# A change to a kernel

A Trainium2 kernel in raw Bass. Each change is traced through the code before it is run; then its result is given, and at the end why.

## The inputs

From the reference program:

~~~python
D_MODEL = 2048
BATCH = 1
SEQ = 256
DEPTH = 2
HEAD_DIM = 128
EPS = 1e-6
DN_QK_HEADS = 8
DN_V_HEADS = 16
DN_DK = 128
DN_DV = 128
DN_CONV = 4
DN_CHUNK = 64
SW_HEADS = 8
SW_PATTERNS = ((128, 1), (512, 4), (2048, 16))
SW_GROUPS = 3
SW_BLOCK = 128
ROPE_THETA = 500000.0
ROPE_DIM = HEAD_DIM // 4
SC_WIDTH = 3072
SC_CONV = 3
A_Q = DN_QK_HEADS * DN_DK
A_K = DN_QK_HEADS * DN_DK
A_V = DN_V_HEADS * DN_DV
A_Z = A_V
B_Q = SW_GROUPS * SW_HEADS * HEAD_DIM
B_K = SW_HEADS * HEAD_DIM
B_V = SW_HEADS * HEAD_DIM
B_Z = B_V
HYB_IN = A_Q + A_K + A_V + A_Z + 2 * DN_V_HEADS + B_Q + B_K + B_V + B_Z
HYB_MIX = A_V + B_V
N_EVEN = (DEPTH + 1) // 2
N_ODD = DEPTH // 2
DEPTH_2 = 1
SSM_WIDTH = D_MODEL // 2
SSM_GROUP = 16
SSM_GROUPS = SSM_WIDTH // SSM_GROUP
SSM_STATE = 64
DT_MIN = 0.001
DT_MAX = 0.1
ATTN_HEADS = 8
ATTN_WIDTH = ATTN_HEADS * HEAD_DIM
MOBA_BLOCK = 256
MOBA_TOPK = 3
Q_BLOCK = 128
REL_BUCKETS = 32
REL_MAX_DIST = 128
D_FF = 4 * D_MODEL
N_MOD = 6
NEG_INF = -1e30
def setup_inputs(seed=0):
    out = dict(first_inputs(seed))
    for name, value in second_inputs(seed + 1).items():
        if name != "x":
            out[name + "_2"] = value
    return out
def setup_inputs(seed=0):
    import zlib
    import numpy as np
    out = dict(_drawn_inputs(seed))
    spreads = {}
    factors = {'rel_bias_2': 3.609,
     'norm_mix_g_2': 8.0,
     'ssm_a_re_2': 64.0,
     'ssm_a_im_2': 64.0,
     'ssm_log_dt_2': 64.0,
     'ssm_b_re_2': 64.0,
     'ssm_b_im_2': 64.0,
     'ssm_c_re_2': 64.0,
     'ssm_c_im_2': 64.0,
     'w_glu_2': 2.712,
     'b_glu_2': 61.92,
     'norm_mlp_g_2': 6.132,
     'norm_final_g_2': 7.811}
    for name, (base, spread) in spreads.items():
        noise = np.random.default_rng([zlib.crc32(name.encode()), seed]).standard_normal(out[name].shape)
        drawn = base * np.exp(spread * noise) if base else spread * noise
        out[name] = __import__('jax').numpy.asarray(drawn.astype(out[name].dtype))
    for name, factor in factors.items():
        out[name] = (out[name] * factor).astype(out[name].dtype)
    return out
~~~

## The kernel

This version passes the check below. Parts that the changes do not touch are left out, as marked.

~~~python
import math
import numpy as np
import concourse.bass as bass
from concourse import mybir
P = 128
T = 256
D = 2048
KC = D // P
EPS = 1e-6
NEG = -1e30
F32 = mybir.dt.float32
F32R = mybir.dt.float32r
# ... lines 13 to 16 left out
V_HEADS = 16
# ... lines 18 to 26 left out
SLAB_N = 4
SLAB = SLAB_K * SLAB_N * P
# ... lines 29 to 34 stand in the diff
N_HYB = QK_HEADS * HYB_GROUPS_PER_HEAD
OUT_A_K, OUT_B_K = 16, 8
# ... lines 37 to 46 left out
CONST_WIDTHS = [
    ("ident", 128), ("upper", 128), ("ones", 128),
# ... lines 49 to 55 stand in the diff
    at, out = 0, {}
    for name, w in widths:
# ... lines 58 to 68 left out
def program(nc, stack, ins, out_d):
    base0 = 16512
    top = [base0]
    named = [0]
    def place(name, shape, dt=F32):
        n = 4
        for s in shape[1:]:
            n *= s
        n = (n + 31) // 32 * 32
        t = nc.alloc_sbuf_tensor_at(name, list(shape), dt, offset=top[0])
        top[0] += n
        assert top[0] <= 229368, (name, top[0])
        return t
# ... lines 82 to 85 left out
    xs = place("xs", [P, KC, 2 * T], F32R)
# ... lines 87 to 94 left out
    rn = place("rn", [P, 8])
    mhalf = place("mhalf", [P, 8])
    dnh = place("dnh", [P, 8])
    hid_at = top[0]
# ... lines 99 to 115 left out
    ident, upper, ones = C("ident"), C("upper"), C("ones")
    top[0] = arena + 16384
# ... lines 118 to 120 left out
    top[0] = arena
    hyc = place("hyc", [P, HYC_N])
    def H(name):
        at, w = HYC[name]
        return hyc[:, at:at + w]
    cb = place("cb", [P, 4, 4 + T])
    qkv = place("qkv", [P, 4, T])
# ... lines 128 to 132 left out
    gB = place("gB", [P, 4, P])
    eg = place("eg", [P, 2, P])
# ... lines 135 to 141 stand in the diff
    Xm = place("Xm", [P, 4, 64])
    vn0 = place("vn0", [P, 2, P])
# ... lines 144 to 147 left out
    gsel = place("gsel", [P, 4])
    gcum = place("gcum", [P, V_HEADS, 2])
    gnat = place("gnat", [P, V_HEADS, 2])
    ngcum = place("ngcum", [P, V_HEADS, 2])
    beta = place("beta", [P, V_HEADS, 2])
    bhalf = place("bhalf", [P, V_HEADS, 2])
    bexp = place("bexp", [P, V_HEADS, 2])
# ... lines 155 to 161 stand in the diff
    vnat = place("vnat", [P, T])
    bzs = place("bzs", [P, T])
    bth = place("bth", [P, T])
    yb = place("yb", [P, T])
# ... lines 166 to 174 stand in the diff
    uu = place("uu", [P, 4, T])
    pc = place("pc", [P, 4, 2 + T])
    yv = place("yv", [P, 4, T])
    sth = place("sth", [P, 4, T])
    sc_end = top[0]
    top[0] = x_at - 4 * (4 * SLAB + 512)
    ada_at = top[0]
# ... lines 182 to 184 left out
    top[0] = arena2
# ... lines 186 to 203 left out
    top[0] = hid_at
# ... lines 205 to 211 left out
    top[0] = hid_at + 24 * 2 * T * 4
# ... lines 213 to 225 left out
    top[0] = second
# ... lines 227 to 229 left out
    top[0] = hid_at + 24 * 2 * T * 4
# ... lines 231 to 240 left out
    top[0] = toep_at
    ATT_BUFS = ((qvs, mSb, mPT, mvn, my, msm), (place("qvs1", [P, 2, T]), place("mSb1", [P, 384]),
                place("mPT1", [P, 384]), place("mvn1", [P, T]), place("my1", [P, T]), place("msm1", [P, 8])))
    top[0] = second
# ... lines 245 to 249 left out
    def sem(name):
        return stack.enter_context(nc.semaphore(name))
    G = [stack.enter_context(nc.psum_tensor(f"gemm{n}", [P, 512], F32)) for n in range(4)]
    ps0, ps1, ps2, ps3 = [stack.enter_context(nc.psum_tensor(f"side{n}", [P, 512], F32)) for n in range(4)]
# ... lines 254 to 265 left out
    norm_sq, norm_sum, norm_var, norm_rn, norm_bc = (sem("norm_" + n) for n in ("sq", "sum", "var", "rn", "bc"))
    norm_y, norm_hi, xs_ready = sem("norm_y"), sem("norm_hi"), sem("xs_ready")
    dve_step, act_step, pool_step = sem("dve_step"), sem("act_step"), sem("pool_step")
    setup = sem("setup")
    Z = {}
    def S(name):
        if name not in Z:
            Z[name] = sem(name)
        return Z[name]
    def wait_lo(eng, q, slot):
        wait(eng, lo_ready[slot], q + 1)
    def walk(q0, nslabs, split, hook=None, slot0=0, pool=POOL_REST, after=None):
        for sl in range(nslabs):
            nxt = sl + AHEAD
            split(q0 + nxt // RING, nxt % RING, pool if after is None or nxt < nslabs else after)
            if hook is not None:
                hook(slot0 + 2 * sl)
                hook(slot0 + 2 * sl + 1)
    Q_OUTA = N_HYB * 2
# ... lines 285 to 301 left out
    G_MRG = G_QKV + 2
    G_WO = G_MRG + 12
# ... lines 304 to 315 stand in the diff
    ADA_2 = {2 * m: m for m in range(8)}
    ADA_3 = {3 * (m // 2) + m % 2: m for m in range(8)}
# ... lines 318 to 326 left out
    def four(ap):
        return ap.unsqueeze(1).to_broadcast([P, 4, ap.shape[1]])
    block = stack.enter_context(nc.Block())
    @block.sync
    def _(sp):
# ... lines 332 to 341 left out
        sp.dma_start(wab_at[:], ins["wab"]).then_inc(loads["hyb"], 16)
# ... lines 343 to 390 left out
    def _(pe):
        mm = nc.tensor.matmul
        def group(g, q0, nslabs, rhs, ready, hook=None, slot0=0):
            for sl in range(nslabs):
# ... lines 395 to 398 left out
                for n in range(SLAB_N):
                    if sl == 0:
                        wait(pe, bank_freed, 4 * g + n - 3)
                    for k in range(SLAB_K):
# ... lines 403 to 406 left out
                        mm(G[n][:, :], wh[:, slot, at:at + P], xk, start=first, stop=False,
                           skip_group_check=True)
                        op = mm(G[n][:, T:2 * T], wl[:, slot, at:at + P], xk[:, 0:T], start=False, stop=last,
                                skip_group_check=True)
# ... lines 411 to 423 left out
        def norm(n):
            wait(pe, norm_sq, SQ_BEFORE[n] + 4)
            for j in range(4):
                for c in range(2):
                    op = mm(ps0[:, c:c + 1], norm_bufs[n][0][:, j, c * P:(c + 1) * P], ones[:, 0:1],
                            start=(j == 0 and c == 0), stop=(j == 3), skip_group_check=True)
# ... lines 430 to 454 stand in the diff
                pe.wait_ge(S("d_sq"), it + 1)
                for a in range(2):
                    for c in range(2):
                        op = mm(ps0[:, 2 * a + c:2 * a + c + 1], sqq[:, a, c * P:(c + 1) * P], ones[:, 0:1],
                                start=True, stop=True)
                op.then_inc(S("p_norm"), 1)
# ... lines 461 to 477 stand in the diff
                pe.wait_ge(S("a_eg"), it + 1)
                for c in range(2):
                    nc.tensor.transpose(ps0[:, c * P:(c + 1) * P], qkv[:, 1, c * P:(c + 1) * P], ident)
                for j in range(4):
                    op = nc.tensor.transpose(ps1[:, j * P:(j + 1) * P],
                                             qkv[:, 2 + j // 2, (j % 2) * P:(j % 2 + 1) * P], ident)
                op.then_inc(S("p_nat"), 1)
            elif s == 4:
                pe.wait_ge(S("d_A"), it + 1)
                for j in range(4):
                    op = nc.tensor.transpose(ps2[:, j * P:(j + 1) * P], gB[:, j, :], ident)
                op.then_inc(S("p_AT"), 1)
            elif s < 23:
                lv, part = (s - 5) // 3 + 1, (s - 5) % 3
                b = 1 << lv
                if part == 0:
# ... lines 494 to 499 stand in the diff
                    op.then_inc(S("p_X"), 1)
                elif part == 1:
# ... lines 502 to 504 left out
                    for j in range(4):
                        op = mm(ps0[:, 256 + j * 64:256 + (j + 1) * 64], Em[:, j, :], Xm[:, j, :], start=True, stop=True)
# ... lines 507 to 539 left out
            elif s == 27:
                pe.wait_ge(S("a_o"), it + 1)
                for j in range(4):
                    op = mm(ps2[:, j:j + 1], sqo[:, j, :], ones[:, 0:1], start=True, stop=True)
                op.then_inc(S("p_osum"), 1)
# ... lines 545 to 576 stand in the diff
                pe.wait_ge(S("b_p"), it + 1)
                for j in range(3):
                    op = nc.tensor.transpose(ps3[:, j * P:(j + 1) * P], Pb[:, j * P:(j + 1) * P], ident)
                op.then_inc(S("bp_pt"), 1)
            elif k == 7:
                pe.wait_ge(S("b_pt"), it + 1)
                mm(ps3[:, 0:T], vnat[:, 0:P], PT[:, 0:T], start=True, stop=False, skip_group_check=True)
                mm(ps3[:, P:T], vnat[:, P:T], PT[:, T:T + P], start=False, stop=True,
                   skip_group_check=True).then_inc(S("bp_o"), 1)
        def heads(it):
            def hook(slot):
                if slot in DELTA_AT:
                    delta(DELTA_AT[slot], it)
                if slot in ATTN_AT:
                    attn(ATTN_AT[slot], it)
            return hook
# ... lines 593 to 595 left out
        for gi in range(3):
            group(gi, 2 * gi, 8, xs_of, xs_wait(0), lambda slot: gates(GATE_PE.get(slot)), 16 * gi)
# ... lines 598 to 606 left out
        for gi in range(3):
# ... lines 608 to 635 left out
        def ssm(j):
            def hook(slot):
# ... lines 638 to 664 left out
        mm(ps0[0:8, :], rel_sb[:, :], L("onehot")[0:32, :], start=True, stop=True).then_inc(S("tp_set"), 1)
# ... lines 666 to 668 left out
        for n in range(4):
            if n >= 1:
                pe.wait_ge(S("t_set"), n + 1)
            mm(ps0[:, :], L("flip"), toep[:, 2 * n:2 * n + 2, :], start=True, stop=True).then_inc(S("tp_set"), 1)
# ... lines 673 to 723 left out
    def _(act):
        A = nc.scalar.activation
        steps = [0]
        def link(op):
            steps[0] += 1
            op.then_inc(act_step, 1)
            act.wait_ge(act_step, steps[0])
# ... lines 731 to 733 left out
        def split(q, slot, _):
# ... lines 735 to 737 left out
            A(wh[:, slot, :], raw[:, slot, :], ACT.Copy).then_inc(hi_ready, 1)
        def evac(g, q_end):
            for n in range(SLAB_N):
# ... lines 741 to 745 left out
                A(tmp[:, n, :], G[n][:, T:2 * T], ACT.Copy).then_inc(tmp_ready, 1)
        def norm(n, m=None):
# ... lines 748 to 753 left out
            for q in range(4):
                act.wait_ge(norm_y, 4 * m + q + 1)
                o = xs[:, 4 * q:4 * q + 4, 0:T]
                if shift_of(n) is None:
                    A(o, y[:, :, :], ACT.Copy).then_inc(norm_hi, 1)
# ... lines 759 to 763 left out
        for slot in range(AHEAD):
            split(0, slot, POOL_ALL)
        norm(0, 0)
# ... lines 767 to 783 stand in the diff
            if slot == 26:
                act.wait_ge(S("d_conv"), h + 1)
                A(th[:, :, :], qkv[:, :, :], ACT.Tanh, scale=0.5).then_inc(S("a_tanh"), 1)
            elif slot == 30:
                act.wait_ge(S("d_silu"), h + 1)
                A(sqq[:, 0:2, :], qkv[:, 0:2, :], ACT.Square).then_inc(S("d_sq"), 1)
        def delta(s, it):
# ... lines 791 to 802 left out
            elif s == 3:
                act.wait_ge(S("p_nat"), it + 1)
                for j in range(4):
                    v, c = j // 2, j % 2
                    A(kb[:, j, :], ps0[:, c * P:(c + 1) * P], ACT.Copy, scale=bexp[:, 2 * it + v, c:c + 1])
                    A(rhsv[:, j, :], ps1[:, j * P:(j + 1) * P], ACT.Copy, scale=bhalf[:, 2 * it + v, c:c + 1])
# ... lines 809 to 814 stand in the diff
                A(Em[:, :, :], ps1[:, :], ACT.Copy).then_inc(S("a_E"), 1)
            elif s == 23:
                act.wait_ge(S("p_v0"), it + 1)
                A(vn0[:, :, :], ps2[:, 0:2 * P], ACT.Copy)
                A(wTn[:, :, :], ps2[:, 2 * P:4 * P], ACT.Copy, scale=-1.0).then_inc(S("a_v0"), 1)
            elif s == 26:
                act.wait_ge(S("p_o"), it + 1)
                A(osb[:, :, :], ps1[:, :], ACT.Copy)
                A(sqo[:, :, :], ps1[:, :], ACT.Square).then_inc(S("a_o"), 1)
            elif s == 28:
                act.wait_ge(S("ya"), it + 1)
                A(hid[:, bass.ds(2 * it, 2), 0:T], yh[:, :, :].rearrange("p j i -> p (j i)"), ACT.Copy
                  ).then_inc(S("ya_hi"), 1)
        def attn(k, it):
# ... lines 829 to 838 stand in the diff
                  accum_out=smx[:, 3:4]).then_inc(S("ba_e"), 1)
            elif k == 6:
                act.wait_ge(S("bp_pt"), it + 1)
                A(PT[:, :], ps3[:, 0:384], ACT.Copy).then_inc(S("b_pt"), 1)
            elif k == 7:
                act.wait_ge(S("yb"), it + 1)
                A(hid[:, 16 + it, 0:T], yb[:, :], ACT.Copy).then_inc(S("yb_hi"), 1)
        def heads(it):
            def hook(slot):
                if slot in DELTA_AT:
                    delta(DELTA_AT[slot], it)
                if slot in ATTN_AT:
                    attn(ATTN_AT[slot], it)
# ... lines 852 to 858 stand in the diff
            conv(slot, 0)
        def both(h):
            before = heads(h - 1)
            def hook(slot):
                before(slot)
                conv(slot, h)
            return hook
        hyb(0, first_head)
# ... lines 867 to 873 stand in the diff
                act.dma_start(x[:], ins["x"]).then_inc(loads["xback"], 16)
            evac(G_OUTA + gi, Q_OUTA + 2 * gi + 2)
        with act.Fori(0, 4) as i:
            walk(Q_OUTB + i, 4, split)
# ... lines 878 to 880 left out
        with act.Fori(0, N_SC_ITER) as j:
# ... lines 882 to 887 left out
            A(hid[:, bass.ds(4 * j, 4), 0:T], yv[:, :, :], ACT.Copy).then_inc(S("sc_hi"), 1)
# ... lines 889 to 906 left out
        def ssm(j):
            def hook(slot):
                if slot == 0:
                    A(bs[:, 0, :], bb1[:, bass.ds(j * P, P)], ACT.Copy)
                    A(bs[:, 1, :], bb2[:, bass.ds(j * P, P)], ACT.Copy).then_inc(S("m_bs"), 1)
# ... lines 912 to 918 left out
        with act.Fori(0, SSM_CHUNKS) as j:
# ... lines 920 to 926 left out
            A(hid2[:, 16 + j, 0:T], uT[:, j, :], ACT.Copy).then_inc(S("m_hi"), 1)
        for i in range(2):
# ... lines 929 to 935 left out
            A(hid2[:, 4 * i:4 * i + 4, 0:T], uT[:, 4 * i:4 * i + 4, :], ACT.Copy).then_inc(S("glu_hi"), 1)
# ... lines 937 to 955 left out
        with act.Fori(0, B_HEADS // 2) as pair:
            for s in range(2):
                h, qv = 2 * pair + s, ATT_BUFS[s][0]
                A(qv[:, 0, :], att[:, 3 * h, :], ACT.Copy, scale=DK_SCALE)
                A(qv[:, 1, :], att[:, 3 * h + 2, :], ACT.Copy).then_inc(S("t_qv"), 1)
# ... lines 961 to 968 left out
            for s in range(2):
                h, pt = 2 * pair + s, ATT_BUFS[s][2]
                act.wait_ge(S("tp_pt"), h + 1)
                A(pt[:, :], ATT_BANKS[s][2][:, 0:384], ACT.Copy).then_inc(S("t_pt"), 1)
            for s in range(2):
                h, yh_ = 2 * pair + s, ATT_BUFS[s][4]
                act.wait_ge(S("t_y"), h + 1)
                A(hid2[:, 8 + h, 0:T], yh_[:, :], ACT.Copy).then_inc(S("t_hi"), 1)
        with act.Fori(0, 4) as i:
# ... lines 978 to 989 left out
            A(hid2[:, bass.ds(16 + 4 * i, 4), 0:T], macc[:, :, :], ACT.Copy).then_inc(S("mrg_hi"), 1)
# ... lines 991 to 994 left out
        with act.Fori(0, FF_QUARTERS) as c:
            with act.Fori(0, 4) as i:
# ... lines 997 to 999 left out
                A(hid2[:, bass.ds(4 * i, 4), 0:T], mt[:, :, :], ACT.Copy).then_inc(S("ff_hi"), 1)
# ... lines 1001 to 1004 left out
    def _(pool):
        def split(q, slot, mine):
# ... lines 1007 to 1011 left out
            nc.gpsimd.tensor_tensor(wl[:, slot, :], raw[:, slot, :], wh[:, slot, :].bitcast(F32),
                                    ALU.subtract).then_inc(lo_ready[slot], 1)
        def norm(n):
            pool.wait_ge(norm_var, n + 1)
            nc.gpsimd.tensor_tensor(rn[:, 0:2], nrm[:, 0:2], mhalf[:, 0:2], ALU.pow).then_inc(norm_rn, 1)
        def heads(it):
# ... lines 1018 to 1024 stand in the diff
                elif s == 27:
                    pool.wait_ge(S("d_onrm"), it + 1)
# ... lines 1027 to 1047 stand in the diff
        norm(1)
        with pool.Fori(0, 48) as i:
            walk(Q_SC + i, 4, split)
        with pool.Fori(0, 12) as i:
            walk(Q_SCOUT + i, 4, split)
# ... lines 1053 to 1056 left out
        def tables(j):
            def hook(slot):
# ... lines 1059 to 1088 left out
    def _(dve):
        tt, ts, stt = nc.vector.tensor_tensor, nc.vector.tensor_scalar, nc.vector.scalar_tensor_tensor
        steps = [0]
        def link(op):
            steps[0] += 1
            op.then_inc(dve_step, 1)
            dve.wait_ge(dve_step, steps[0])
# ... lines 1096 to 1098 left out
        def split(q, slot, pools):
# ... lines 1100 to 1104 left out
            tt(wl[:, slot, :], raw[:, slot, :], wh[:, slot, :].bitcast(F32), ALU.subtract).then_inc(lo_ready[slot], 1)
# ... lines 1106 to 1108 left out
        def added(g):
            dve.wait_ge(bank_freed, 4 * g + 4)
# ... lines 1111 to 1117 left out
        def norm(n, m, w, into=None):
# ... lines 1119 to 1126 left out
            ts(nrm[:, 0:2], ps0[:, 0:2], 1.0 / D, EPS, ALU.mult, ALU.add).then_inc(norm_var, 1)
# ... lines 1128 to 1168 left out
        def hc(t):
            return t[:, :, :].rearrange("p h c -> p c h")
# ... lines 1171 to 1202 stand in the diff
            if slot in TAP_AT:
                tap = TAP_AT[slot]
                if tap == 0:
                    added(3 * h)
# ... lines 1207 to 1217 left out
            elif slot == 28:
                dve.wait_ge(S("a_tanh"), h + 1)
                stt(qkv[:, :, :], th[:, :, :], 1.0, qkv[:, :, :], ALU.add, ALU.mult).then_inc(S("d_silu"), 1)
        def delta(s, it):
            if s == 0:
                dve.wait_ge(S("p_norm"), it + 1)
                ts(nrm[:, 0:4], ps0[:, 0:4], 4 * EPS, None, ALU.add).then_inc(S("d_nrm"), 1)
                dve.wait_ge(S("a_z"), it + 1)
                stt(zs[:, :, :], th[:, 2:4, :], 1.0, zz[:, :, :], ALU.add, ALU.mult)
            elif s == 1:
                dve.wait_ge(S("p_bc"), it + 1)
                stt(qkv[:, 0, :], qkv[:, 0, :], DK_SCALE, ps0[:, 0:T], ALU.mult, ALU.mult)
                tt(qkv[:, 1, :], qkv[:, 1, :], ps0[:, T:2 * T], ALU.mult).then_inc(S("d_qk"), 1)
                pv = ps1[:, :].rearrange("p (j i) -> p j i", j=4)
                tt(gA[:, :, :], pv, four(H("mask_t")), ALU.add)
                tt(gB[:, :, :], pv, four(H("mask_s")), ALU.add).then_inc(S("d_gm"), 1)
            elif s == 2:
                dve.wait_ge(S("p_kk"), it + 1)
# ... lines 1236 to 1254 stand in the diff
                b = 1 << lv
                if part == 0:
                    dve.wait_ge(S("p_X"), 6 * it + lv)
                    mask = H("levels")[:, (lv - 1) * 64:lv * 64]
                    tt(Xm[:, :, :], ps0[:, 0:256].rearrange("p (j i) -> p j i", j=4), four(mask), ALU.mult
                       ).then_inc(S("d_X"), 1)
                elif part == 1:
                    dve.wait_ge(S("p_DX"), 6 * it + lv)
                    left = Dm[:, :, :].rearrange("p j (m two b) -> p j m two b", two=2, b=b)[:, :, :, 0, :]
                    pv = ps0[:, 256:512].rearrange("p (j m b) -> p j m b", j=4, b=b)
                    tt(left, pv, left, ALU.add).then_inc(S("d_D"), 1)
# ... lines 1266 to 1273 left out
            elif s == 27:
                dve.wait_ge(S("p_osum"), it + 1)
                ts(nrm[:, 4:8], ps2[:, 0:4], 1.0 / P, EPS, ALU.mult, ALU.add).then_inc(S("d_onrm"), 1)
            elif s == 28:
                dve.wait_ge(S("p_obc"), it + 1)
                yf = yh[:, :, :].rearrange("p j i -> p (j i)")
                link(stt(yf, osb[:, :, :].rearrange("p j i -> p (j i)"), dnh[:, 0:1], ps2[:, :], ALU.mult, ALU.mult))
                tt(yf, yf, zs[:, :, :].rearrange("p v i -> p (v i)"), ALU.mult).then_inc(S("ya"), 1)
                dve.wait_ge(S("ya_hi"), it + 1)
                yv2 = yh[:, :, :].rearrange("p (v c) i -> p v (c i)", v=2)
# ... lines 1284 to 1317 stand in the diff
                dve.wait_ge(S("b_p2"), 2 * it + 1)
                tt(Pb[:, :], Pb[:, :], Sb[:, 2, :], ALU.add).then_inc(S("b_p2"), 1)
# ... lines 1320 to 1322 left out
            elif k == 7:
                dve.wait_ge(S("bp_o"), it + 1)
                stt(yb[:, :], ps3[:, 0:T], 0.5, bzs[:, :], ALU.mult, ALU.mult).then_inc(S("yb"), 1)
# ... lines 1326 to 1328 left out
        def heads(it):
            def hook(slot):
                if slot in DELTA_AT:
                    delta(DELTA_AT[slot], it)
                if slot in ATTN_AT:
                    attn(ATTN_AT[slot], it)
# ... lines 1335 to 1341 stand in the diff
                           (zz[:, n, :] if n < 2 else bb[:, n - 2, :]) if gi == 1 else bb[:, n + 2, :])
                    add(g, n, out)
        def first_head(slot):
            gates(GATE_DVE.get(slot))
            conv(slot, 0)
        def both(h):
            before = heads(h - 1)
            def hook(slot):
                before(slot)
                conv(slot, h)
            return hook
        hyb(0, first_head)
        dve.wait_ge(loads["hyb"], 32)
        with dve.Fori(1, QK_HEADS) as h:
            restart()
# ... lines 1357 to 1363 stand in the diff
                ts(smx[:, 0:1], smx[:, 0:1], 0.0, None, ALU.mult).then_inc(S("first_done"), 1)
# ... lines 1365 to 1367 left out
        with dve.Fori(0, 4) as i:
            restart()
            walk(Q_OUTB + i, 4, split)
# ... lines 1371 to 1385 left out
        def ada(g, m):
            dve.wait_ge(ada_in[m % ADA_RING], 16 * (2 * g + m // ADA_RING + 1))
            for k in range(2):
# ... lines 1389 to 1393 left out
                else:
                    stt(aacc[:, :], src, w, aacc[:, :], ALU.mult, ALU.add).then_inc(S("ada_used"), 1)
                    dve.wait_ge(S("ada_used"), 8 * g + m + 1)
        def beside(g, at, first=0):
            def hook(slot):
# ... lines 1399 to 1401 left out
        def ada_out(g):
            dve.wait_ge(S("ada_sum"), g + 1)
            tt(mod[:, bass.ds(4 * g, 4)], ps2[:, 0:4], V("b_ada", 4 * g, 4), ALU.add).then_inc(S("ada_mod"), 1)
        with dve.Fori(0, N_SC_ITER) as j:
            restart()
            for gi in range(4):
# ... lines 1408 to 1425 left out
                elif gi == 3:
                    dve.wait_ge(S("sca_t"), j + 1)
                    link(stt(cc[:, :, :], sth[:, :, :], 1.0, cc[:, :, :], ALU.add, ALU.mult))
                    stt(yv[:, :, :], yv[:, :, :], 0.5, cc[:, :, :], ALU.mult, ALU.mult).then_inc(S("sc_y"), 1)
# ... lines 1430 to 1435 left out
        R = [trg[:, r, :] for r in range(8)]
# ... lines 1437 to 1473 left out
        with dve.Fori(0, 4) as i:
# ... lines 1475 to 1479 left out
            tt(x[:, bass.ds(4 * i, 4), :], x[:, bass.ds(4 * i, 4), :], uu[:, :, :], ALU.add).then_inc(x_ready, 1)
# ... lines 1481 to 1550 left out
        def ssm(j):
            def hook(slot):
# ... lines 1553 to 1574 left out
        with dve.Fori(0, SSM_CHUNKS) as j:
# ... lines 1576 to 1581 left out
            stt(yt[:, :], uT[:, j, :], V("ssm_d", j, 1), ps2[:, 0:T], ALU.mult, ALU.add).then_inc(S("m_y"), 1)
# ... lines 1583 to 1605 left out
        tt(bvec[:, :], ps0[0:8, :], L("negrow")[0:8, :], ALU.add).then_inc(S("t_set"), 1)
# ... lines 1607 to 1681 left out
        with dve.Fori(0, FF_QUARTERS) as c:
            restart()
            link(nc.vector.memset(macc[:, :, :], 0.0))
            with dve.Fori(0, 4) as i:
# ... lines 1686 to 1690 left out
                stt(mt[:, :, :], fx[:, :, :], 0.0, fx[:, :, :], ALU.max, ALU.mult).then_inc(S("ff"), 1)
# ... lines 1692 to 1700 left out
def _pad_cols(a, n=P):
    out = np.zeros((n, a.shape[1]), np.float32)
    out[:a.shape[0]] = a
    return out
def constant_tables():
# ... lines 1706 to 1714 left out
    nm0 = -((r // 2 == c // 2) & (r == c + 1)).astype(f)
# ... lines 1716 to 1718 left out
    for window, dil in ((128, 1), (512, 4), (2048, 16)):
        rel = q - k
        ok = (rel >= 0) & (rel % dil == 0) & (rel <= window)
        m = np.where(ok, 0.0, NEG).astype(f)
        blocks += [m[0:P, 0:P], m[P:, 0:P], m[P:, P:]]
    half = 16
# ... lines 1725 to 1739 stand in the diff
    nf = np.maximum(n, 1).astype(f)
    large = 16 + (np.log(nf / f(16)) / f(math.log(128 / 16)) * f(16)).astype(np.int32)
    bucket = np.where(n < 16, n, np.minimum(large, 31))
    onehot = ((np.arange(32)[:, None] == bucket[None, :]) & (rel >= 0)[None, :]).astype(f)
    negrow = np.tile(np.where(rel >= 0, 0.0, NEG).astype(f)[None, :], (8, 1))
    top = (i < 64)
# ... lines 1746 to 1754 left out
        out.append(np.ascontiguousarray(np.concatenate([tabs[name] for name, _ in widths], 1), dtype=f))
# ... lines 1756 to 1763 left out
def lay_out(i):
# ... lines 1765 to 1768 left out
    for h in range(QK_HEADS):
        qkv = [h, 8 + h, 16 + 2 * h, 17 + 2 * h]
# ... lines 1771 to 1837 left out
~~~

## The check

Each version is built for the chip and then run in the instruction-level simulator with its race detector on. The run must end, and the outputs must be finite and agree with the reference within bounds. A version can fail by a data race, a semaphore race, a deadlock, NaN or inf, wrong values, a read of memory that it has not written, or a refusal by the build. The simulator fills memory that was never written with NaN and refuses most reads of bytes that still belong to an earlier tile. The race detector takes semaphore waits and drains, with what follows from them, as order. Queue order serves between TensorE's matmuls and transposes, except in the row-tile case below; on another engine it does not order a compute instruction's write after an earlier compute instruction's read, whatever the distance. It also counts as data races, when nothing orders them, two engines on one PSUM bank and 32-partition quadrant, reads included; two matmuls from different row tiles of one tiling mode into one bank and quadrant; and two Pool instructions in which different Q7 cores both read or both write the same 16 partitions, the cores being counted from each operand's start partition. A wait on an engine's compute instruction covers its earlier compute instructions. Most reads of SBUF or PSUM bytes last written under another tensor's name are refused, padding included.

## Change 1, to the kernel above

~~~diff
--- before.py
+++ after.py
@@ -29,6 +29,7 @@
 RING = 4
 AHEAD = 3
 POOL_ALL = (0, 1, 2, 3)
+POOL_NONE = ()
 POOL_REST = (1, 3)
 KSLABS = KC // SLAB_K
 HYB_GROUPS_PER_HEAD = 3
@@ -49,7 +50,7 @@
 ]
 HYB_CONST_WIDTHS = [
     ("mask_t", 128), ("mask_s", 128), ("nm0", 128), ("nm0t", 128), ("levels", 6 * 64),
-    ("att_mask", 3 * 384), ("cos", 256), ("sin", 256), ("rot", 32),
+    ("att_mask", 3 * 384), ("cos", 256), ("sin", 256), ("sel", 32),
 ]
 LATE_CONST_WIDTHS = [("flip", 128), ("onehot", 512), ("negrow", 512), ("emask", 8), ("sgn", 1), ("nsgn", 1)]
 def offsets(widths):
@@ -135,7 +136,6 @@
     kb = place("kb", [P, 4, P])
     kd = place("kd", [P, 2, P])
     rhsv = place("rhsv", [P, 4, P])
-    wab_off = top[0]
     AT = place("AT", [P, 4, P])
     Dm = place("Dm", [P, 4, P])
     Em = place("Em", [P, 4, P])
@@ -155,7 +155,7 @@
     kdecf = place("kdecf", [P, V_HEADS, 2])
     gt = place("gt", [P, 6, 2 * V_HEADS])
     bb = place("bb", [P, 6, T])
-    rb = place("rb", [32, 2, T])
+    rb = nc.alloc_sbuf_tensor_at("rb", [32, 4, T], F32, offset=top[0])
     Sb = place("Sb", [P, PATTERNS, 384])
     Pb = place("Pb", [P, 384])
     PT = place("PT", [P, 384])
@@ -166,9 +166,10 @@
     smx = place("smx", [P, 8])
     osb, sqo = AT, Dm
     yh = kb
-    wab_at = nc.alloc_sbuf_tensor_at("wab", [P, KC, 32], F32, offset=wab_off)
-    wabh = nc.alloc_sbuf_tensor_at("wabh", [P, KC, 32], F32R, offset=wab_off + 2048)
-    wabl = nc.alloc_sbuf_tensor_at("wabl", [P, KC, 32], F32R, offset=wab_off + 4096)
+    gates_at = hid_at + 8 * 2 * T * 4
+    wab2 = nc.alloc_sbuf_tensor_at("wab2", [P, KC, P], F32R, offset=gates_at)
+    wab_at = nc.alloc_sbuf_tensor_at("wab", [P, KC, 32], F32, offset=gates_at + KC * P * 4)
+    gsum = nc.alloc_sbuf_tensor_at("gsum", [64, 2 * T], F32, offset=gates_at + KC * (P + 32) * 4)
     top[0] = arena
     top[0] = arena
     cc = place("cc", [P, 4, T])
@@ -304,12 +305,13 @@
     G_FF = G_WO + 4
     assert Q_END * 4 == ins["stream"].shape[0] - RING
     DELTA_AT = {1 + int(s * 1.55): s for s in range(29)}
-    ATTN_AT = {**{3 + 4 * k: k for k in range(8)}, 25: 8}
+    ATTN_AT = {3: 0, 6: 1, 11: 2, 16: 3, 21: 4, 26: 5, 31: 6, 36: 7}
+    HALVES = [*range(16, 32), *range(0, 16)]
     outa_chunks = list(range(0, 12)) + list(range(16, 20))
     outb_chunks = list(range(12, 16)) + list(range(20, 24))
     TAP_AT = {17: 0, 19: 1, 21: 2, 23: 3}
-    GATE_PE, GATE_ACT = {33: 0, 39: 1}, {18: 0, 35: 1, 37: 2, 41: 3}
-    GATE_DVE = {20: 0, 34: 1, 36: 2, 38: 3, 40: 4, 42: 5}
+    GATE_PE, GATE_ACT = {24: 0, 31: 1, 39: 2}, {12: 0, 35: 1, 37: 2, 41: 3}
+    GATE_DVE = {14: 0, 27: 1, 34: 2, 36: 3, 38: 4, 40: 5, 42: 6}
     TABLE_AT = {s: g for g, s in enumerate((0, 1, 3, 4, 6, 8, 9, 11))}
     SCAN_AT = {s: g for g, s in enumerate((2, 3, 5, 6, 8, 10, 11, 13))}
     SUM_AT = {5: (0,), 6: (1,), 8: (2,), 10: (3,), 11: (4,), 13: (5,), 15: (6, 7)}
@@ -430,25 +432,29 @@
             op.then_inc(norm_sum, 1)
             wait(pe, norm_rn, n + 1)
             for c in range(2):
-                op = mm(ps1[:, c * P:(c + 1) * P], rn[:, c:c + 1].to_broadcast([P, P]), ident, start=True, stop=True)
+                op = nc.tensor.transpose(ps1[:, c * P:(c + 1) * P], rn[:, c:c + 1].to_broadcast([P, P]), ident)
             op.then_inc(norm_bc, 1)
         def gates(step):
             if step == 0:
+                pe.wait_ge(S("l_half"), 2)
                 pe.wait_ge(S("gate_dve"), 1)
-                for c in range(2):
-                    for k in range(KC):
-                        lh = xs[:, k, c * P:(c + 1) * P]
-                        ll = xs[:, k, T + c * P:T + (c + 1) * P]
-                        o = ps0[:, 32 * c:32 * c + 32]
-                        mm(o, lh, wabh[:, k, :], start=(k == 0), stop=False, skip_group_check=True)
-                        mm(o, lh, wabl[:, k, :], start=False, stop=False, skip_group_check=True)
-                        op = mm(o, ll, wabh[:, k, :], start=False, stop=(k == KC - 1), skip_group_check=True)
+                for k in range(KC):
+                    op = mm(ps0[:, :], wab2[:, k, :], xs[:, k, :], start=(k == 0), stop=(k == KC - 1))
                 op.then_inc(S("gate_pe"), 1)
             elif step == 1:
-                pe.wait_ge(S("gate_dve"), 4)
+                pe.wait_ge(S("gate_dve"), 2)
                 for c in range(2):
-                    mm(ps1[:, 16 * c:16 * c + 16], upper, gnat[:, :, c], start=True, stop=True)
-                    op = mm(ps1[:, 32 + 16 * c:48 + 16 * c], ones, gnat[:, :, c], start=True, stop=True)
+                    o = ps1[:, 32 * c:32 * c + 32]
+                    mm(o, gsum[0:64, c * P:(c + 1) * P], H("sel")[0:64, :], start=True, stop=False,
+                       skip_group_check=True)
+                    op = mm(o, gsum[0:32, T + c * P:T + (c + 1) * P], H("sel")[0:32, :], start=False, stop=True,
+                            skip_group_check=True)
+                op.then_inc(S("gate_pe"), 1)
+            elif step == 2:
+                pe.wait_ge(S("gate_dve"), 5)
+                for c in range(2):
+                    mm(ps0[:, 16 * c:16 * c + 16], upper, gnat[:, :, c], start=True, stop=True)
+                    op = mm(ps0[:, 32 + 16 * c:48 + 16 * c], ones, gnat[:, :, c], start=True, stop=True)
                 op.then_inc(S("gate_pe"), 1)
         def delta(s, it):
             if s == 0:
@@ -461,17 +467,15 @@
             elif s == 1:
                 pe.wait_ge(S("l_rn"), it + 1)
                 for j in range(4):
-                    mm(ps0[:, j * P:(j + 1) * P], rn[:, j:j + 1].to_broadcast([P, P]), ident, start=True, stop=True)
+                    nc.tensor.transpose(ps0[:, j * P:(j + 1) * P], rn[:, j:j + 1].to_broadcast([P, P]), ident)
                 for j in range(4):
-                    op = mm(ps1[:, j * P:(j + 1) * P], gsel[:, j:j + 1].to_broadcast([P, P]), upper,
-                            start=True, stop=True)
+                    op = nc.tensor.transpose(ps1[:, j * P:(j + 1) * P], gsel[:, j:j + 1].to_broadcast([P, P]), ident)
                 op.then_inc(S("p_bc"), 1)
             elif s == 2:
                 pe.wait_ge(S("d_qk"), it + 1)
                 for c in range(2):
-                    kc_ = qkv[:, 1, c * P:(c + 1) * P]
-                    mm(ps2[:, c * P:(c + 1) * P], kc_, kc_, start=True, stop=True)
-                    op = mm(ps2[:, (2 + c) * P:(3 + c) * P], kc_, qkv[:, 0, c * P:(c + 1) * P], start=True, stop=True)
+                    qk_ = ps2[:, :].rearrange("p (a c i) -> p a c i", a=2, c=2)[:, :, c, :]
+                    op = mm(qk_, qkv[:, 1, c * P:(c + 1) * P], qkv[:, 0:2, c * P:(c + 1) * P], start=True, stop=True)
                 op.then_inc(S("p_kk"), 1)
             elif s == 3:
                 pe.wait_ge(S("d_gm"), it + 1)
@@ -494,6 +498,7 @@
                     wait(pe, S("d_D"), 7 * it + lv)
                     if lv == 1:
                         pe.wait_ge(S("a_nat"), it + 1)
+                        pe.wait_ge(S("a_AT"), it + 1)
                     for j in range(4):
                         left = Dm[:, j, :].rearrange("p (m two b) -> p m two b", two=2, b=b)[:, :, 0, :]
                         op = mm(ps0[:, j * 64:(j + 1) * 64], AT[:, j, :], left, start=True, stop=True)
@@ -545,32 +550,26 @@
             elif s == 28:
                 pe.wait_ge(S("l_orn"), it + 1)
                 for j in range(4):
-                    op = mm(ps2[:, j * P:(j + 1) * P], rn[:, 4 + j:5 + j].to_broadcast([P, P]), ident,
-                            start=True, stop=True)
+                    op = nc.tensor.transpose(ps2[:, j * P:(j + 1) * P], rn[:, 4 + j:5 + j].to_broadcast([P, P]), ident)
                 op.then_inc(S("p_obc"), 1)
         def attn(k, it):
-            if k < 2:
+            if k == 1:
                 pe.wait_ge(bank_freed, 12 * it + 12)
-                if k == 1:
-                    pe.wait_ge(S("b_rope"), 2 * it + 1)
-                mm(ps3[0:32, :], H("rot"), bb[:, 2 * k:2 * k + 2, :], start=True, stop=True
-                   ).then_inc(S("bp_rope"), 1)
-            elif k == 2:
-                pe.wait_ge(S("b_rope"), 2 * it + 2)
                 for c in range(2):
                     op = nc.tensor.transpose(ps3[:, c * P:(c + 1) * P], bb[:, 4, c * P:(c + 1) * P], ident)
                 op.then_inc(S("bp_vn"), 1)
-            elif k == 3:
+            elif k == 2:
                 pe.wait_ge(S("b_vn"), it + 1)
+                pe.wait_ge(S("b_rope"), it + 1)
                 for a in range(PATTERNS):
                     op = mm(ps3[:, a * P:(a + 1) * P], bb[:, a, 0:P], bb[:, 3, 0:P], start=True, stop=True)
                 op.then_inc(S("bp_s"), 1)
-            elif k == 4:
+            elif k == 3:
                 pe.wait_ge(S("b_s"), 3 * it + 1)
                 for a in range(2):
                     op = mm(ps3[:, a * T:(a + 1) * T], bb[:, a, P:T], bb[:, 3, :], start=True, stop=True)
                 op.then_inc(S("bp_s"), 1)
-            elif k == 5:
+            elif k == 4:
                 pe.wait_ge(S("b_s"), 3 * it + 2)
                 mm(ps3[:, 0:T], bb[:, 2, P:T], bb[:, 3, :], start=True, stop=True).then_inc(S("bp_s"), 1)
             elif k == 6:
@@ -767,17 +766,17 @@
         def gates(step):
             if step == 0:
                 act.wait_ge(loads["hyb"], 32)
-                A(wabh[:, :, :], wab_at[:, :, :], ACT.Copy).then_inc(S("gate_act"), 1)
+                A(wab2[:, :, 0:32], wab_at[:, :, :], ACT.Copy).then_inc(S("gate_act"), 1)
             elif step == 1:
-                act.wait_ge(S("gate_dve"), 2)
+                act.wait_ge(S("gate_dve"), 3)
                 A(gt[:, 1, :], gt[:, 0, :], ACT.Exp, scale=-1.0).then_inc(S("gate_act"), 1)
                 A(gt[:, 3, :], gt[:, 2, :], ACT.Exp, scale=-1.0).then_inc(S("gate_act"), 1)
                 A(gt[:, 5, :], V("a_log"), ACT.Exp).then_inc(S("gate_act"), 1)
             elif step == 2:
-                act.wait_ge(S("gate_dve"), 3)
+                act.wait_ge(S("gate_dve"), 4)
                 A(gt[:, 3, :], gt[:, 3, :], ACT.Ln).then_inc(S("gate_act"), 1)
             elif step == 3:
-                act.wait_ge(S("gate_dve"), 5)
+                act.wait_ge(S("gate_dve"), 6)
                 A(bexp[:, :, :], gcum[:, :, :], ACT.Exp).then_inc(S("gate_act"), 1)
                 A(kdecf[:, :, :], kdecf[:, :, :], ACT.Exp).then_inc(S("gate_act"), 1)
         def conv(slot, h):
@@ -809,6 +808,9 @@
                 for v in range(2):
                     op = A(kd[:, v, :], ps0[:, 0:P], ACT.Copy, scale=kdecf[:, 2 * it + v, 0:1])
                 op.then_inc(S("a_nat"), 1)
+            elif s == 4:
+                act.wait_ge(S("p_AT"), it + 1)
+                A(AT[:, :, :], ps2[:, :], ACT.Copy).then_inc(S("a_AT"), 1)
             elif 5 <= s < 23 and (s - 5) % 3 == 2:
                 lv = (s - 5) // 3 + 1
                 act.wait_ge(S("p_E"), 6 * it + lv)
@@ -829,10 +831,10 @@
             if k == 0:
                 act.wait_ge(bank_freed, 12 * it + 12)
                 A(bth[:, :], bb[:, 5, :], ACT.Tanh, scale=0.5).then_inc(S("ba_z"), 1)
-            elif k == 2:
+            elif k == 1:
                 act.wait_ge(S("bp_vn"), it + 1)
                 A(vnat[:, :], ps3[:, 0:T], ACT.Copy).then_inc(S("b_vn"), 1)
-            elif k == 5:
+            elif k == 4:
                 act.wait_ge(S("b_mx"), it + 1)
                 A(Sb[:, :, 0:P], Sb[:, :, 0:P], ACT.Exp, bias=smx[:, 0:1], accum_out=smx[:, 2:3])
                 A(Sb[:, :, P:3 * P], Sb[:, :, P:3 * P], ACT.Exp, bias=smx[:, 1:2],
@@ -852,7 +854,7 @@
             return hook
         def hyb(h, hook=None):
             for gi in range(3):
-                walk(6 * h + 2 * gi, 8, split, hook, 16 * gi, POOL_ALL)
+                walk(6 * h + 2 * gi, 8, split, hook, 16 * gi, POOL_NONE)
                 evac(3 * h + gi, 6 * h + 2 * gi + 2)
         def first_head(slot):
             gates(GATE_ACT.get(slot))
@@ -867,7 +869,7 @@
         with act.Fori(1, QK_HEADS) as h:
             hyb(h, both(h))
         for gi in range(4):
-            walk(Q_OUTA + 2 * gi, 8, split, heads(7) if gi < 3 else None, 16 * gi, POOL_ALL,
+            walk(Q_OUTA + 2 * gi, 8, split, heads(7) if gi < 3 else None, 16 * gi, POOL_NONE,
                  None if gi < 3 else POOL_REST)
             if gi == 3:
                 act.wait_ge(S("first_done"), 1)
@@ -1018,7 +1020,7 @@
             def hook(slot):
                 s = DELTA_AT.get(slot)
                 if s == 0:
-                    nc.gpsimd.tensor_copy(gsel[:, :], gcum_g(it))
+                    nc.gpsimd.tensor_copy(gsel[:, :], gcum[:, bass.ds(2 * it, 2), :])
                     pool.wait_ge(S("d_nrm"), it + 1)
                     nc.gpsimd.tensor_tensor(rn[:, 0:4], nrm[:, 0:4], mhalf[:, 0:4], ALU.pow
                                             ).then_inc(S("l_rn"), 1)
@@ -1027,21 +1029,20 @@
                     nc.gpsimd.tensor_tensor(rn[:, 4:8], nrm[:, 4:8], mhalf[:, 4:8], ALU.pow
                                             ).then_inc(S("l_orn"), 1)
             return hook
-        def gcum_g(it):
-            return gnat[:, bass.ds(2 * it, 2), :]
         nc.gpsimd.memset(mhalf[:, :], -0.5).then_inc(S("l_half"), 1)
-        pool.wait_ge(S("l_half"), 1)
+        nc.gpsimd.memset(wab2[:, :, 64:P].bitcast(F32), 0.0).then_inc(S("l_half"), 1)
+        pool.wait_ge(S("l_half"), 2)
         for slot in range(AHEAD):
             split(0, slot, POOL_ALL)
         norm(0)
         for gi in range(3):
-            walk(2 * gi, 8, split, pool=POOL_ALL)
-        pool.wait_ge(S("gate_pe"), 2)
+            walk(2 * gi, 8, split, pool=POOL_NONE)
+        pool.wait_ge(S("gate_dve"), 6)
         with pool.Fori(1, QK_HEADS) as h:
             for gi in range(3):
-                walk(6 * h + 2 * gi, 8, split, heads(h - 1), 16 * gi, POOL_ALL)
+                walk(6 * h + 2 * gi, 8, split, heads(h - 1), 16 * gi, POOL_NONE)
         for gi in range(4):
-            walk(Q_OUTA + 2 * gi, 8, split, heads(7) if gi < 3 else None, 16 * gi, POOL_ALL,
+            walk(Q_OUTA + 2 * gi, 8, split, heads(7) if gi < 3 else None, 16 * gi, POOL_NONE,
                  None if gi < 3 else POOL_REST)
         with pool.Fori(0, 4) as i:
             walk(Q_OUTB + i, 4, split)
@@ -1171,32 +1172,35 @@
         def gates(step):
             if step == 0:
                 dve.wait_ge(S("gate_act"), 1)
-                tt(wabl[:, :, :], wab_at[:, :, :], wabh[:, :, :].bitcast(F32), ALU.subtract
+                tt(wab2[:, :, 32:64], wab_at[:, :, :], wab2[:, :, 0:32].bitcast(F32), ALU.subtract
                    ).then_inc(S("gate_dve"), 1)
             elif step == 1:
                 dve.wait_ge(S("gate_pe"), 1)
-                pv = ps0[:, 0:64].rearrange("p (c a h) -> p c a h", c=2, a=2)
+                nc.vector.tensor_copy(gsum[:, :], ps0[0:64, :]).then_inc(S("gate_dve"), 1)
+            elif step == 2:
+                dve.wait_ge(S("gate_pe"), 2)
+                pv = ps1[:, 0:64].rearrange("p (c a h) -> p c a h", c=2, a=2)
                 link(nc.vector.tensor_copy(ch(0), pv[:, :, 0, :]))
                 link(tt(ch(4), pv[:, :, 1, :], V("dt_bias").rearrange("p (c h) -> p c h", c=2), ALU.add))
                 stt(gt[:, 2, :], gt[:, 4, :], -1.0, gt[:, 4, :], ALU.mult, ALU.max).then_inc(S("gate_dve"), 1)
-            elif step == 2:
+            elif step == 3:
                 dve.wait_ge(S("gate_act"), 4)
                 ts(gt[:, 3, :], gt[:, 3, :], 1.0, None, ALU.add).then_inc(S("gate_dve"), 1)
                 link(ts(gt[:, 1, :], gt[:, 1, :], 1.0, None, ALU.add))
                 link(nc.vector.reciprocal(gt[:, 1, :], gt[:, 1, :]))
                 link(nc.vector.tensor_copy(hc(beta), ch(1)))
                 link(ts(bhalf[:, :, :], beta[:, :, :], 0.5, None, ALU.mult))
-            elif step == 3:
+            elif step == 4:
                 dve.wait_ge(S("gate_act"), 5)
                 link(stt(gt[:, 4, :], gt[:, 4, :], 0.0, gt[:, 3, :], ALU.max, ALU.add))
                 stt(hc(gnat), ch(5), -1.0, ch(4), ALU.mult, ALU.mult).then_inc(S("gate_dve"), 1)
-            elif step == 4:
-                dve.wait_ge(S("gate_pe"), 2)
-                pg = ps1[:, 0:64].rearrange("p (a c h) -> p a c h", a=2, c=2)
+            elif step == 5:
+                dve.wait_ge(S("gate_pe"), 3)
+                pg = ps0[:, 0:64].rearrange("p (a c h) -> p a c h", a=2, c=2)
                 link(nc.vector.tensor_copy(hc(gcum), pg[:, 0]))
                 link(ts(ngcum[:, :, :], gcum[:, :, :], -1.0, None, ALU.mult))
                 tt(hc(kdecf), pg[:, 1], hc(gcum), ALU.subtract).then_inc(S("gate_dve"), 1)
-            elif step == 5:
+            elif step == 6:
                 dve.wait_ge(S("gate_act"), 7)
                 link(tt(bexp[:, :, :], bexp[:, :, :], beta[:, :, :], ALU.mult))
         def conv(slot, h):
@@ -1236,19 +1240,20 @@
                 dve.wait_ge(S("a_dec"), it + 1)
                 for j in range(4):
                     v, c = j // 2, j % 2
-                    stt(gB[:, j, :], ps2[:, c * P:(c + 1) * P], beta[:, 2 * it + v, c:c + 1], gB[:, j, :],
+                    stt(gB[:, j, :], ps2[:, (2 + c) * P:(3 + c) * P], beta[:, 2 * it + v, c:c + 1], gB[:, j, :],
                         ALU.mult, ALU.mult)
                 two = gA[:, :, :].rearrange("p (v c) i -> p v (c i)", v=2)
-                tt(two, ps2[:, 2 * P:4 * P].unsqueeze(1).to_broadcast([P, 2, 2 * P]), two, ALU.mult)
+                tt(two, ps2[:, 0:2 * P].unsqueeze(1).to_broadcast([P, 2, 2 * P]), two, ALU.mult)
                 tt(qe[:, :, :], qkv[:, 0, P:T].unsqueeze(1).to_broadcast([P, 2, P]), eg[:, :, :], ALU.mult
                    ).then_inc(S("d_A"), 1)
+            elif s == 3:
+                dve.wait_ge(S("d_A"), it + 1)
+                link(tt(Dm[:, :, :], gB[:, :, :], four(H("nm0")), ALU.mult))
+                tt(Dm[:, :, :], Dm[:, :, :], four(ident), ALU.add)
             elif s == 4:
                 dve.wait_ge(S("p_AT"), it + 1)
                 pv = ps2[:, :].rearrange("p (j i) -> p j i", j=4)
-                nc.vector.tensor_copy(AT[:, :, :], pv)
-                tt(Dm[:, :, :], gB[:, :, :], four(H("nm0")), ALU.mult)
                 link(tt(Em[:, :, :], pv, four(H("nm0t")), ALU.mult))
-                tt(Dm[:, :, :], Dm[:, :, :], four(ident), ALU.add)
                 tt(Em[:, :, :], Em[:, :, :], four(ident), ALU.add).then_inc(S("d_D"), 1)
             elif 5 <= s < 23:
                 lv, part = (s - 5) // 3 + 1, (s - 5) % 3
@@ -1284,34 +1289,33 @@
                 low(hid[:, bass.ds(2 * it, 2), T:2 * T], yv2, hid[:, bass.ds(2 * it, 2), 0:T]
                     ).then_inc(S("ya_lo"), 1)
         def attn(k, it):
-            if k < 2:
-                dve.wait_ge(S("bp_rope"), 2 * it + k + 1)
-                two = bb[0:32, 2 * k:2 * k + 2, :]
-                cosb, sinb = (H(n)[0:32, :].unsqueeze(1).to_broadcast([32, 2, T]) for n in ("cos", "sin"))
-                tt(rb[:, :, :], ps3[0:32, :].rearrange("p (a i) -> p a i", a=2), sinb, ALU.mult)
-                tt(two, two, cosb, ALU.mult).then_inc(S("b_cos"), 1)
-                dve.wait_ge(S("b_cos"), 2 * it + k + 1)
-                tt(two, two, rb[:, :, :], ALU.add).then_inc(S("b_rope"), 1)
-                if k == 0:
-                    dve.wait_ge(S("ba_z"), it + 1)
-                    stt(bzs[:, :], bth[:, :], 1.0, bb[:, 5, :], ALU.add, ALU.mult)
-            elif k in (3, 4, 5):
-                dve.wait_ge(S("bp_s"), 3 * it + k - 2)
+            if k == 0:
+                added(3 * it + 2)
+                qk = bb[0:32, 0:4, :]
+                cosb, sinb = (H(n)[0:32, :].unsqueeze(1).to_broadcast([32, 4, T]) for n in ("cos", "sin"))
+                link(nc.vector.stream_shuffle(rb[:, :, :], qk, HALVES))
+                tt(qk, qk, cosb, ALU.mult)
+                link(tt(rb[:, :, :], rb[:, :, :], sinb, ALU.mult))
+                tt(qk, qk, rb[:, :, :], ALU.add).then_inc(S("b_rope"), 1)
+                dve.wait_ge(S("ba_z"), it + 1)
+                stt(bzs[:, :], bth[:, :], 1.0, bb[:, 5, :], ALU.add, ALU.mult)
+            elif k in (2, 3, 4):
+                dve.wait_ge(S("bp_s"), 3 * it + k - 1)
                 m = H("att_mask").rearrange("p (a i) -> p a i", a=3)
-                if k == 3:
+                if k == 2:
                     sel, pv = (slice(0, 3), slice(0, P)), ps3[:, 0:384].rearrange("p (a i) -> p a i", a=3)
-                elif k == 4:
+                elif k == 3:
                     sel, pv = (slice(0, 2), slice(P, 3 * P)), ps3[:, :].rearrange("p (a i) -> p a i", a=2)
                 else:
                     sel, pv = (slice(2, 3), slice(P, 3 * P)), ps3[:, 0:T].unsqueeze(1)
                 stt(Sb[:, sel[0], sel[1]], pv, DK_SCALE, m[:, sel[0], sel[1]], ALU.mult, ALU.add
                     ).then_inc(S("b_s"), 1)
-                if k == 5:
+                if k == 4:
                     dve.wait_ge(S("b_s"), 3 * it + 3)
                     nc.vector.tensor_reduce(smx[:, 0:1], Sb[:, :, 0:P], AX.XY, ALU.max, negate=True)
                     nc.vector.tensor_reduce(smx[:, 1:2], Sb[:, :, P:3 * P], AX.XY, ALU.max, negate=True
                                             ).then_inc(S("b_mx"), 1)
-            elif k == 8:
+            elif k == 5:
                 dve.wait_ge(S("ba_e"), it + 1)
                 nc.vector.reciprocal(smx[:, 4:6], smx[:, 2:4])
                 tt(Pb[:, :], Sb[:, 0, :], Sb[:, 1, :], ALU.add).then_inc(S("b_p2"), 1)
@@ -1335,7 +1339,7 @@
             return hook
         def hyb(h, hook=None):
             for gi in range(3):
-                walk(6 * h + 2 * gi, 8, split, hook, 16 * gi, POOL_ALL)
+                walk(6 * h + 2 * gi, 8, split, hook, 16 * gi, POOL_NONE)
                 g = 3 * h + gi
                 for n in range(4):
                     out = (cb[:, n, 4:4 + T] if gi == 0 else
@@ -1357,7 +1361,7 @@
             hyb(h, both(h))
         restart()
         for gi in range(4):
-            walk(Q_OUTA + 2 * gi, 8, split, heads(7) if gi < 3 else None, 16 * gi, POOL_ALL,
+            walk(Q_OUTA + 2 * gi, 8, split, heads(7) if gi < 3 else None, 16 * gi, POOL_NONE,
                  None if gi < 3 else POOL_REST)
             if gi == 3:
                 dve.wait_ge(S("ya_lo"), 8)
@@ -1725,15 +1729,12 @@
     inv = np.power(f(500000.0), -np.arange(half, dtype=f) * f(2.0) / f(32))
     ang = (np.arange(T, dtype=f)[:, None] * inv[None, :]).astype(f)
     cos, sin = np.cos(ang).astype(f).T, np.sin(ang).astype(f).T
-    rot = np.zeros((32, 32), f)
-    for d in range(half):
-        rot[d + half, d] = -1.0
-        rot[d, d + half] = 1.0
+    sel = (np.arange(64)[:, None] % 32 == np.arange(32)[None, :]).astype(f)
     hyc = {
         "mask_t": np.where(c >= r, 0.0, NEG).astype(f), "mask_s": np.where(c < r, 0.0, -NEG).astype(f),
         "nm0": nm0, "nm0t": nm0.T, "levels": np.concatenate(levels, 1),
         "att_mask": np.concatenate(blocks, 1), "cos": _pad_cols(np.concatenate([cos, cos])),
-        "sin": _pad_cols(np.concatenate([sin, sin])), "rot": _pad_cols(rot),
+        "sin": _pad_cols(np.concatenate([-sin, sin])), "sel": _pad_cols(sel),
     }
     rel = 255 - np.arange(512)
     n = np.maximum(rel, 0)
~~~

### Trace

1. The hunks in order.
- `POOL_NONE` is added; `rot` becomes `sel`; `wab_off` goes.
- `rb` becomes [32,4,T], allocated at `top[0]` without advancing it, so it overlays `Sb`.
- `wab2` (F32R), `wab`, `gsum` are placed at `hid_at + 8*2*T*4`.
- `ATTN_AT` and the gate slots are renumbered; `HALVES` is added.
- PE: broadcast matmuls become transposes (norm, s=1, s=28); gates get three steps (ps0, ps1, ps0); s=2 merges into a strided ps2 output; lv 1 waits `a_AT`; attn loses the rope matmuls.
- ACT: writes `wab2[:,:,0:32]`; `gate_dve` waits shift; new s=4 copy ps2 to `AT`.
- Pool: `gsel` from `gcum`, memset of `wab2[:,:,64:P]`, waits `l_half` 2 and `gate_dve` 6.
- DVE: seven gate steps, ps2 halves swapped, new s=3, reduced s=4, rope by `stream_shuffle`.
- Walks use `POOL_NONE`; tables `sin` and `sel` change.

2. Space. `wab2` is 16·128·4 = 8192 bytes, `wab` 2048, `gsum` 2048. They cover 16384 to 28672 past `hid_at`, that is `hid` chunks 8 to 13 at 2048 bytes each. Chunk 8 is first written by head it=4 (`hid[:, bass.ds(2 * it, 2), 0:T]`), long after the gates of head 0. Other tenants of that range lie in lines left out. `rb` needs 4096 bytes per partition; `Sb` has 3·384·4 = 4608, so it fits.

3. Gate counts. `gate_dve` increments: DVE steps 0..5 give 1, 2, 3, 4, 5, 6. PE waits 1, 2, 5; ACT waits 3, 4, 6; Pool waits 6. `gate_pe` gives 1, 2, 3 and DVE steps 1, 2, 5 wait 1, 2, 3. `gate_act` gives 1, then 2-4, 5, 6-7; DVE waits 1, 4, 5, 7. Every wait names its producer. Slots ascend along the chain: ACT 12, DVE 14, PE 24, DVE 27, PE 31, DVE 34, ACT 35, DVE 36, ACT 37, DVE 38, PE 39, DVE 40, ACT 41, DVE 42. No cycle appears.

4. Gate data. `wab2` columns 0:32 come from ACT, 32:64 from DVE, 64:128 from the Pool memset; PE waits `l_half` 2 and `gate_dve` 1, and the latter follows `gate_act` 1. The memset goes through `.bitcast(F32)` into a tensor read as F32R; the Trainium skill does not say whether the build accepts that. ps0 rows 0:32 hold hi·(xh|xl), rows 32:64 lo·(xh|xl). `sel[r, j] = (r % 32 == j)` adds rows j and j+32 for columns c·P, and the second matmul adds hi·xl: the three former terms. The two matmuls both start at partition 0 with K=64 and K=32. PE step 2 rewrites ps0 after `gate_dve` 5, which covers the step 1 copy out of ps0.

5. `l_half`. Two increments from Pool in queue order, both waits ask for 2: only the full count meets them.

6. `gsel`. Formerly `gsel[:, j]` broadcast times `upper` produced the cumulative sum along the free axis. Now `gcum` is already cumulative and the transpose lays it along the free axis; the value matches. `gcum` is written in DVE step 5 before the increment to 6, which Pool awaits.

7. s=2 layout. With `"p (a c i)"`, a=0 is `qkv[:,0]` (q) in columns 0:256 and a=1 (k) in 256:512. DVE now reads kk at `(2 + c) * P` and kq at `0:2 * P`. The swap is consistent. The second `start=True` clears bits only, and nothing accumulates.

8. New DVE s=3, slot 1+int(4.65) = 5. `dve.wait_ge(S("d_A"), it + 1)` orders the read of `gB`; `link` orders the second `Dm` operation. PE reads `Dm` after `d_D` 7·it+1, incremented by the later s=4 instruction, and a wait covers earlier instructions of that engine. `sqo` aliases `Dm`; its PE read at s=27 of the previous head precedes `p_osum`, which DVE awaited.

9. s=4, slot 1+int(6.2) = 7, it=0. PE writes four transposes into `ps2[:, j * P:(j + 1) * P]` and increments `p_AT` to 1. ACT then runs `act.wait_ge(S("p_AT"), it + 1)` and `A(AT[:, :, :], ps2[:, :], ACT.Copy).then_inc(S("a_AT"), 1)`. DVE runs `dve.wait_ge(S("p_AT"), it + 1)` and `link(tt(Em[:, :, :], pv, four(H("nm0t")), ALU.mult))` with `pv = ps2[:, :]`. ps2 is [128, 512] fp32, one whole bank, and both read all four quadrants.

10. Is there an order between these two reads? `a_AT` is awaited only by PE, at `lv == 1`. ACT's copy waits on nothing from DVE's s=4: `d_D` is awaited by PE only. An indirect path through `split` would need a DVE split after ACT's hook to come before DVE's read. In `walk`, both engines call `split` for sl=3 and then `hook(6)`, `hook(7)`. DVE's split depends on `hi_ready` from ACT's split of that slab, which precedes ACT's hook 7; ACT's next split follows it, and the DVE split that depends on it follows DVE's hook 7. DVE's s=3 in slot 5 and attn k=1 in slot 6 add no wait on ACT's slot 7. In the other direction ACT at slot 6 waits `bp_vn` from PE, issued before PE's s=4. Both reads are released by the same increment and nothing else separates them. The Trainium skill, "PSUM — Partial Sum Buffer", states that ScalarE and VectorE on one bank and quadrant collide even when both only read, and the check counts that pair as a data race. Before the change DVE did both reads on its own queue. The pair recurs for it=0 through 7, first in the trip h=1.

11. Rope, slot 3. `added(3 * it + 2)` waits `bank_freed` 12·it+12, the value PE used. `stream_shuffle` reads `qk` and is linked before `tt(qk, qk, cosb)` writes it. The linked `rb` multiply comes after the cos multiply, so that wait covers both before the add. `sin` rows [-sin, sin] with swapped halves give the former rotation. `rb` over `Sb`: the previous head's reads of `Sb` at k=5 end in `b_p2`, awaited in the printed lines at 2·it+1, with the remaining lines left out; the wait in `added(3 * it + 2)`, on adds that DVE issues after them, covers them. `Sb` is rewritten under its own name at k=2 (blocks 0..2, 0:P), k=3 and k=4 before any read, and k=2 follows `b_rope` through PE's `bp_s`.

12. Attn counts. `b_rope` now gains 1 per head, PE waits it+1. `bp_s` waits are 3·it+1, +2, +3 for k=2,3,4, matching three increments. ps3 at k=1 is written after the previous head's k=7 read, covered by `bank_freed` from later DVE adds. Slots 21 (exp), 26 (k=5), 31 (k=6) ascend.

13. `POOL_NONE` is passed alike on ACT, Pool and DVE, so DVE takes every low split in those walks; the selecting lines of `split` are left out.

14. Weighing. Counts, layouts and values in the printed lines hold. The broadcast transposes, the bitcast memset and `stream_shuffle` on 32 partitions carry some build risk that no printed line decides. The unordered ACT and DVE reads of ps2 at s=4 exist on every schedule and are met in the first head's delta. The forecast is a data race on the ps2 bank.

Verdict before the run: it fails with a data race (chance of passing: 5 in 100).

### Result

The version failed with a data race.

~~~text
PsumBankConflict: PSUM bank conflict (core 0): DVE READ(side2) and the earlier Activation READ(side2) both use PSUM bank 6, partitions 0-31, and nothing orders them: the earlier instruction is Activation instruction #79 and engine DVE is only synchronized with Activation instructions through #77.
Prior Instruction I-6777 : ACT Activation wait:S[p_AT]>=R[Activation_Activation___fori_6648_i_snap_6651] out=[dt.float32@AT_82_set:[[512, 128], [1, 512]]] in=[dt.float32@side2_set:[[512, 128], [1, 512]], 0, 1, 0] func=ActivationFunctionType.Copy  update:S[a_AT]++1
Current Instruction I-9720 : DVE TensorTensor wait:S[p_AT]>=R[DVE_DVE___fori_9611_i_snap_9614] out=[dt.float32@Em_84_set:[[512, 128], [1, 512]]] in=[dt.float32@side2_set:[[512, 128], [1, 512]], dt.float32@hyc_70_set+384:[[2592, 128], [0, 4], [1, 128]]] op=AluOpType.mult  update:S[dve_step]++1
~~~

## Trying a fix

Step 10 of the trace found it: `side2` is `ps2`, bank 6. Activation instruction #79 (I-6777) copies to `AT`, DVE I-9720 multiplies into `Em`, and DVE is synchronized only through Activation #77. DVE must wait for the copy; `a_AT` already marks its end.

~~~diff
--- before.py
+++ after.py
@@ -1252,5 +1252,5 @@
                 tt(Dm[:, :, :], Dm[:, :, :], four(ident), ALU.add)
             elif s == 4:
-                dve.wait_ge(S("p_AT"), it + 1)
+                dve.wait_ge(S("a_AT"), it + 1)
                 pv = ps2[:, :].rearrange("p (j i) -> p j i", j=4)
                 link(tt(Em[:, :, :], pv, four(H("nm0t")), ALU.mult))
~~~

`a_AT` rises once per head, when the ACT copy has finished, and that copy waits on `p_AT`, so DVE's read follows both. ACT's s=4 needs nothing from DVE's s=4, so no cycle appears; the next increment of `a_AT` is ordered after the counted one on ACT. The remaining risk is a later fault that this one hid, in the levels, the attention tail or left-out lines. Chance of passing: 84 in 100.

The patched version passed the check.

The run confirms that one changed wait closes the conflict, and the check met no later fault behind it; it was not run on a chip. The patch cures the fault. It gives up only the overlap of the two readers of ps2, which was the fault itself. PE's wait on `a_AT` at `lv == 1` is now covered by `d_D`, which DVE increments after its own wait, but it does no harm.

## Why change 1 failed

The rule comes from the Trainium skill, "PSUM — Partial Sum Buffer": two engines may not use one bank and quadrant at once, even when both only read. Before the change DVE issued both reads of ps2 at s=4 on its own queue, so no second engine read the bank at that point.

By that page, overlapping reads on a chip raise `PSUM_COLLISION` (status 1004) and mostly return wrong data; not run.

The trace in hindsight. Steps 9 and 10 decided it, and both hold. The run settles step 10's argument about `split`, which rested on left-out lines: no path through them ordered the two reads. The build doubts of steps 4 and 14 are settled, since the broadcast transposes, the bitcast memset and `stream_shuffle` built and stay in the patched version, which passed. Steps 2, 11, 12 and 13 also rested on left-out lines: the tenants of the `hid` range, the end of k=5, the `bank_freed` adds and the choice inside `split`. The pass shows no fault there. Step 13 says too much: in the walk with `gi == 3`, `after` is `POOL_REST`, and `walk` hands that to `split` for its last three slabs, so DVE need not take every low split there.

To carry over. When a PSUM access moves to another engine, list the accesses to the same bank and quadrant that stay behind, reads included. Two engines released by the same PE increment have no order between them from that increment: where both touch one bank and quadrant, order them, for example let one wait for the other, let one read an SBUF copy after waiting for that copy, or keep both reads on one engine.
